# Initial counts for the weight-slot and down-projection semaphores, with the thresholds that use them restated

A Trainium2 kernel in raw Bass, reviewed for correctness before it was run.

## The reference

~~~python
import jax, jax.numpy as jnp
from jax import lax
import numpy as np
D_MODEL = 1024
BATCH = 1
SEQ = 512
DEPTH = 2
CHUNK = 64
N_META = 16
WINDOW = 128
WINDOW_CHUNKS = WINDOW // CHUNK
HEAD_DIM = 64
ATTN_WIDTH = D_MODEL // 2
N_Q_HEADS = ATTN_WIDTH // HEAD_DIM
N_KV_HEADS = max(1, N_Q_HEADS // 4)
GQA_GROUP = N_Q_HEADS // N_KV_HEADS
KV_WIDTH = N_KV_HEADS * HEAD_DIM
ROPE_THETA = 10000.0
POOL_WIDTH = D_MODEL - ATTN_WIDTH
POOL_SIZES = (2, 4, 8, 16)
N_POOL_GROUPS = len(POOL_SIZES)
POOL_GROUP = POOL_WIDTH // N_POOL_GROUPS
IN_WIDTH = ATTN_WIDTH + 2 * KV_WIDTH + POOL_WIDTH
MIX_WIDTH = ATTN_WIDTH + POOL_WIDTH
D_FF = ((8 * D_MODEL // 3 + 127) // 128) * 128
CONV_WIDTH = 3
EPS = 1e-6
NEG_INF = -1e30
kernel_name = "hymba_swa_sink_pool_convffn"
def rms_norm(x, g):
    xf = x.astype(jnp.float32)
    y = xf * lax.rsqrt(jnp.mean(xf * xf, axis=-1, keepdims=True) + EPS)
    return (y * g.astype(jnp.float32)).astype(x.dtype)
def rope_tables(length):
    inv = 1.0 / (ROPE_THETA ** (jnp.arange(0, HEAD_DIM, 2, dtype=jnp.float32) / HEAD_DIM))
    ang = jnp.arange(length, dtype=jnp.float32)[:, None] * inv[None, :]
    return jnp.cos(ang), jnp.sin(ang)
def apply_rope(x, cos, sin):
    xf = x.astype(jnp.float32)
    x1, x2 = jnp.split(xf, 2, axis=-1)
    c = cos[None, :, None, :]
    s = sin[None, :, None, :]
    return jnp.concatenate([x1 * c - x2 * s, x2 * c + x1 * s], axis=-1).astype(x.dtype)
def sink_softmax(s, sink):
    sk = sink.astype(jnp.float32)[..., None]
    m = jnp.maximum(jnp.max(s, axis=-1, keepdims=True), sk)
    p = jnp.exp(s - m)
    return p / (jnp.sum(p, axis=-1, keepdims=True) + jnp.exp(sk - m))
def window_stack(t, n_chunks):
    tp = jnp.pad(t, ((0, 0), (WINDOW_CHUNKS - 1, 0), (0, 0), (0, 0), (0, 0)))
    return jnp.concatenate([tp[:, i:i + n_chunks] for i in range(WINDOW_CHUNKS)], axis=2)
def sliding_sink_attention(q, k, v, sinks):
    B, L = q.shape[:2]
    nc = (L - N_META) // CHUNK
    sk = sinks.reshape(N_KV_HEADS, GQA_GROUP)
    km, vm = k[:, :N_META], v[:, :N_META]
    qm = q[:, :N_META].reshape(B, N_META, N_KV_HEADS, GQA_GROUP, HEAD_DIM)
    s_m = jnp.einsum('bqkgd,bmkd->bqkgm', qm, km, preferred_element_type=jnp.float32)
    p_m = sink_softmax(s_m, sk).astype(v.dtype)
    o_m = jnp.einsum('bqkgm,bmkd->bqkgd', p_m, vm).reshape(B, N_META, N_Q_HEADS * HEAD_DIM)
    qr = q[:, N_META:].reshape(B, nc, CHUNK, N_KV_HEADS, GQA_GROUP, HEAD_DIM)
    kr = k[:, N_META:].reshape(B, nc, CHUNK, N_KV_HEADS, HEAD_DIM)
    vr = v[:, N_META:].reshape(B, nc, CHUNK, N_KV_HEADS, HEAD_DIM)
    kw = window_stack(kr, nc)
    vw = window_stack(vr, nc)
    s_meta = jnp.einsum('bcqkgd,bmkd->bcqkgm', qr, km, preferred_element_type=jnp.float32)
    s_win = jnp.einsum('bcqkgd,bcnkd->bcqkgn', qr, kw, preferred_element_type=jnp.float32)
    chunk_idx = jnp.arange(nc)[:, None]
    back = jnp.repeat(jnp.arange(WINDOW_CHUNKS - 1, -1, -1), CHUNK)[None, :]
    valid = (chunk_idx - back) >= 0
    s_win = jnp.where(valid[None, :, None, None, None, :], s_win, NEG_INF)
    p = sink_softmax(jnp.concatenate([s_meta, s_win], axis=-1), sk).astype(v.dtype)
    o_r = (jnp.einsum('bcqkgm,bmkd->bcqkgd', p[..., :N_META], vm)
           + jnp.einsum('bcqkgn,bcnkd->bcqkgd', p[..., N_META:], vw))
    o_r = o_r.reshape(B, nc * CHUNK, N_Q_HEADS * HEAD_DIM)
    return jnp.concatenate([o_m, o_r], axis=1)
def multiscale_pool(u, w_pool, scale):
    B, L = u.shape[:2]
    uf = u.astype(jnp.float32).reshape(B, L, N_POOL_GROUPS, POOL_GROUP)
    cs = jnp.cumsum(uf, axis=1)
    t = jnp.arange(L)
    outs = []
    for gi, w in enumerate(POOL_SIZES):
        c = cs[:, :, gi]
        prev = jnp.pad(c, ((0, 0), (w, 0), (0, 0)))[:, :L]
        cnt = jnp.minimum(t + 1, w).astype(jnp.float32)[None, :, None]
        outs.append((c - prev) / cnt - uf[:, :, gi])
    pooled = jnp.stack(outs, axis=2).astype(u.dtype)
    y = jnp.einsum('blgc,gcd->blgd', pooled, w_pool).reshape(B, L, POOL_WIDTH)
    return y * scale
def causal_dwconv(h, w, b):
    L = h.shape[1]
    hp = jnp.pad(h, ((0, 0), (CONV_WIDTH - 1, 0), (0, 0)))
    y = b
    for i in range(CONV_WIDTH):
        y = y + hp[:, i:i + L] * w[i]
    return y
def setup_inputs(seed: int = 0) -> dict:
    key = jax.random.key(seed)
    ks = jax.random.split(key, 17)
    def nrm(k, shape, scale):
        return scale * jax.random.normal(k, shape, jnp.float32)
    return {
        "x": nrm(ks[0], (BATCH, SEQ, D_MODEL), 1.0),
        "meta_tokens": nrm(ks[1], (N_META, D_MODEL), 1.0),
        "attn_norm_g": 1.0 + nrm(ks[2], (DEPTH, D_MODEL), 0.02),
        "w_in": nrm(ks[3], (DEPTH, D_MODEL, IN_WIDTH), D_MODEL ** -0.5),
        "q_norm_g": 1.0 + nrm(ks[4], (DEPTH, HEAD_DIM), 0.02),
        "k_norm_g": 1.0 + nrm(ks[5], (DEPTH, HEAD_DIM), 0.02),
        "sinks": nrm(ks[6], (DEPTH, N_Q_HEADS), 0.5),
        "w_pool": nrm(ks[7], (DEPTH, N_POOL_GROUPS, POOL_GROUP, POOL_GROUP), POOL_GROUP ** -0.5),
        "pool_scale": 1.0 + nrm(ks[8], (DEPTH, POOL_WIDTH), 0.02),
        "w_out": nrm(ks[9], (DEPTH, MIX_WIDTH, D_MODEL), MIX_WIDTH ** -0.5),
        "ffn_norm_g": 1.0 + nrm(ks[10], (DEPTH, D_MODEL), 0.02),
        "w_gate": nrm(ks[11], (DEPTH, D_MODEL, D_FF), D_MODEL ** -0.5),
        "w_up": nrm(ks[12], (DEPTH, D_MODEL, D_FF), D_MODEL ** -0.5),
        "conv_w": nrm(ks[13], (DEPTH, CONV_WIDTH, D_FF), CONV_WIDTH ** -0.5),
        "conv_b": nrm(ks[14], (DEPTH, D_FF), 0.01),
        "w_down": nrm(ks[15], (DEPTH, D_FF, D_MODEL), D_FF ** -0.5),
    }
def reference(x, meta_tokens, attn_norm_g, w_in, q_norm_g, k_norm_g, sinks, w_pool,
              pool_scale, w_out, ffn_norm_g, w_gate, w_up, conv_w, conv_b, w_down):
    B = x.shape[0]
    meta = jnp.broadcast_to(meta_tokens.astype(x.dtype)[None], (B, N_META, x.shape[-1]))
    h = jnp.concatenate([meta, x], axis=1)
    L = h.shape[1]
    cos, sin = rope_tables(L)
    q_scale = HEAD_DIM ** -0.5
    splits = [ATTN_WIDTH, ATTN_WIDTH + KV_WIDTH, ATTN_WIDTH + 2 * KV_WIDTH]
    for l in range(DEPTH):
        xn = rms_norm(h, attn_norm_g[l])
        proj = xn @ w_in[l]
        q, k, v, u = jnp.split(proj, splits, axis=-1)
        q = q.reshape(B, L, N_Q_HEADS, HEAD_DIM)
        k = k.reshape(B, L, N_KV_HEADS, HEAD_DIM)
        v = v.reshape(B, L, N_KV_HEADS, HEAD_DIM)
        q = apply_rope(rms_norm(q, q_norm_g[l]), cos, sin) * q_scale
        k = apply_rope(rms_norm(k, k_norm_g[l]), cos, sin)
        attn = sliding_sink_attention(q, k, v, sinks[l])
        pool = multiscale_pool(u, w_pool[l], pool_scale[l])
        h = h + jnp.concatenate([attn, pool], axis=-1) @ w_out[l]
        xn = rms_norm(h, ffn_norm_g[l])
        g = causal_dwconv(xn @ w_gate[l], conv_w[l], conv_b[l])
        h = h + (jax.nn.gelu(g, approximate=False) * (xn @ w_up[l])) @ w_down[l]
    return h[:, N_META:]
_drawn_inputs = setup_inputs
def setup_inputs(seed=0):
    import zlib
    import numpy as np
    out = dict(_drawn_inputs(seed))
    spreads = {}
    factors = {'attn_norm_g': 3.397,
     'q_norm_g': 8.0,
     'k_norm_g': 8.0,
     'sinks': 8.0,
     'pool_scale': 3.806,
     'ffn_norm_g': 2.938,
     'conv_b': 8.0}
    for name, (base, spread) in spreads.items():
        noise = np.random.default_rng([zlib.crc32(name.encode()), seed]).standard_normal(out[name].shape)
        drawn = base * np.exp(spread * noise) if base else spread * noise
        out[name] = __import__('jax').numpy.asarray(drawn.astype(out[name].dtype))
    for name, factor in factors.items():
        out[name] = (out[name] * factor).astype(out[name].dtype)
    return out
~~~

## The kernel before

This version passed the check below.

Parts that the change does not touch are left out, as marked.

~~~python
import concourse.bass as bass
from concourse import mybir
from contextlib import ExitStack
D_MODEL, SEQ, DEPTH = 1024, 512, 2
CHUNK, N_META, HEAD_DIM = 64, 16, 64
N_Q_HEADS, N_KV_HEADS = 8, 2
ATTN_WIDTH = N_Q_HEADS * HEAD_DIM
KV_WIDTH = N_KV_HEADS * HEAD_DIM
POOL_WIDTH = D_MODEL - ATTN_WIDTH
POOL_SIZES = (2, 4, 8, 16)
IN_WIDTH = ATTN_WIDTH + 2 * KV_WIDTH + POOL_WIDTH
D_FF = ((8 * D_MODEL // 3 + 127) // 128) * 128
EPS = 1e-6
ROPE_THETA = 10000.0
P = 128
L = N_META + SEQ
HALF = L // 2
KT = D_MODEL // P
FT = D_FF // P
FI = FT // 2
UC = 2 * P
PAD = max(POOL_SIZES)
NCH = SEQ // CHUNK
NB = NCH + 1
NKEY = N_META + 2 * CHUNK
NWIN = NCH - 1
U_KV, U_U, U_Q, U_POOL, U_OUT = 0, 1, 3, 5, 6
U_FFN = U_OUT + D_MODEL // UC
U_DOWN = U_FFN + 2 * FI
DOWN_K = [(0, 8), (8, 16), (16, FT)]
UNITS = U_DOWN + len(DOWN_K) * (D_MODEL // UC)
R_AG, R_FG, R_PS, R_CW = 0, KT, 2 * KT, 2 * KT + 4
R_CB = R_CW + 3 * FT
R_QG, R_KG = R_CB + FT, R_CB + FT + 1
NPAR = R_KG + 1
C_ID, C_BLK, C_ONE, C_CNT, C_COS, C_SIN = 0, P, 2 * P, 3 * P, 3 * P + 4 * PAD, 3 * P + 4 * PAD + L
NCONST = C_SIN + L
class Psum:
    PROLOGUE = [3, 2, 2, 2]
    def __init__(self):
# ... lines 41 to 45 left out
        order += [("scores", 0), ("probs_T", 1), ("heads", 2)] * NB
        order += [(f"out{t}", (3 + t) % 4) for t in range(KT)] + [("ffn_norm", 3)]
        order += [("gate0", 0), ("gate1", 1), ("up0", 2), ("up1", 3)] * FI
        order += [(f"down{t}", t % 4) for t in range(KT)]
        for name, slot in order:
            self.at.setdefault(name, (slot, self.uses[slot]))
            self.uses[slot] += 1
    def slot(self, name):
        return self.at[name][0]
    def before(self, name, layer, turn=0):
        slot, n = self.at[name]
        return layer * self.uses[slot] + turn + (self.PROLOGUE[slot] + n)
    def before_last_layer(self, name, layer):
        slot, n = self.at[name]
        return layer * self.uses[slot] + (self.PROLOGUE[slot] + n - self.uses[slot])
def build_trunk(nc, x, meta_tokens, attn_norm_g, w_in, q_norm_g, k_norm_g, sinks, w_pool, pool_scale,
                w_out, ffn_norm_g, w_gate, w_up, conv_w, conv_b, w_down, const, out):
    f32, f32r = mybir.dt.float32, mybir.dt.float32r
    ALU, ACT, AX = mybir.AluOpType, mybir.ActivationFunctionType, mybir.AxisListType
    ps = Psum()
    with ExitStack() as ctx:
        def sb(stack, name, shape, dt=f32):
            return stack.enter_context(nc.sbuf_tensor(name, shape, dt))
        def sem(name):
            return ctx.enter_context(nc.semaphore(name))
        h = sb(ctx, "h", [P, KT, L])
        x_hi = sb(ctx, "x_hi", [P, KT, L], f32r)
        x_lo = sb(ctx, "x_lo", [P, KT, L], f32r)
        raw = [sb(ctx, f"raw{s}", [P, 8, UC]) for s in range(2)]
        w_hi = [sb(ctx, f"w_hi{s}", [P, 8, UC], f32r) for s in range(2)]
# ... lines 76 to 91 left out
        with ExitStack() as sc:
# ... lines 93 to 102 left out
            pool_lo = sb(sc, "pool_lo", [P, 4, L], f32r)
            mix_hi = sb(sc, "mix_hi", [P, KT, L], f32r)
            mix_lo = sb(sc, "mix_lo", [P, KT, L], f32r)
            head = sb(sc, "head", [P, 2, L])
            head_sq = sb(sc, "head_sq", [P, L])
# ... lines 108 to 136 left out
        slot = [ctx.enter_context(nc.psum_tensor(f"slot{s}", [P, 2, 512], f32)) for s in range(4)]
        def halves(s):
            return slot[s][:, :, 0:HALF]
        def tok(ap):
            return ap.rearrange("p (a t) -> p a t", a=2)
        x_loaded = [sem(f"x_loaded{t}") for t in range(SEQ // P)]
        meta_loaded, const_loaded, par_loaded = sem("meta_loaded"), sem("const_loaded"), sem("par_loaded")
        sink_loaded = sem("sink_loaded")
        raw_loaded = [sem("raw_loaded0"), sem("raw_loaded1")]
        hi_split = [sem("hi_split0"), sem("hi_split1")]
        lo_split = [sem("lo_split0"), sem("lo_split1")]
        down_used = sem("down_used")
        filled = [sem(f"filled{s}") for s in range(4)]
        evac = [sem(f"evac{s}") for s in range(4)]
        eps_ready = sem("eps_ready")
        par_ready = sem("par_ready")
        xhi_ready, xlo_ready = sem("xhi_ready"), sem("xlo_ready")
        sumsq_ready = sem("sumsq_ready")
        run_ready = sem("run_ready")
        pooled_ready = sem("pooled_ready")
        phi_ready, plo_ready = sem("phi_ready"), sem("plo_ready")
        headsq_ready = sem("headsq_ready")
        headn_ready = sem("headn_ready")
        rotc_ready = sem("rotc_ready")
        rots_ready = sem("rots_ready")
        q_ready = sem("q_ready")
        k_ready = sem("k_ready")
        qk_staged, v_staged = sem("qk_staged"), sem("v_staged")
        nm_ready = sem("nm_ready")
        probs_ready = sem("probs_ready")
        mixhi_ready = sem("mixhi_ready")
        tap2_ready = sem("tap2_ready")
        conv_ready = sem("conv_ready")
        gelu_ready = sem("gelu_ready")
        m_ready = sem("m_ready")
        mhi_ready, mlo_ready = sem("mhi_ready"), sem("mlo_ready")
        dve_par, dve_in, dve_attn, dve_ffn = sem("dve_par"), sem("dve_in"), sem("dve_attn"), sem("dve_ffn")
        pool_sq, pool_run, pool_rot = sem("pool_sq"), sem("pool_run"), sem("pool_rot")
        y_ready, y_stored = [sem("y_ready0"), sem("y_ready1")], [sem("y_stored0"), sem("y_stored1")]
        MIX = 4 + NB
        class Chain:
            def __init__(self, eng, semaphore, turn, per):
                self.eng, self.sem, self.base, self.per, self.n = eng, semaphore, turn * per, per, 0
            def link(self, ins):
                self.n += 1
                ins.then_inc(self.sem, 1)
                self.eng.wait_ge(self.sem, self.base + self.n)
            def close(self):
                assert self.n == self.per, (self.n, self.per)
        def slot_turn(l, unit, pairs=0):
            return l * (UNITS // 2) + pairs + unit // 2
        def unit_rows(unit):
            if unit == U_POOL:
                return 2
            if unit >= U_DOWN:
                a, b = DOWN_K[(unit - U_DOWN) % 3]
                return b - a
            return 8
        def last_user_done(l, unit, i=0):
            old = unit - 2
            if old < 0:
                if old + UNITS == UNITS - 1:
                    name = f"down{KT - 1}"
                    return filled[ps.slot(name)], ps.before_last_layer(name, l) + 1
                return down_used, l * KT
            if old >= U_DOWN:
                j, n = divmod(old - U_DOWN, 3)
                if n < 2:
                    return down_used, l * KT + (2 * j + n + 1)
                name = f"down{2 * j + 1}"
            elif old >= U_FFN:
                name = "gate1" if old == U_FFN else "up1"
            elif old >= U_OUT:
                name = f"out{2 * (old - U_OUT) + 1}"
            else:
                name = {0: "v", 1: "u1", 2: "u3", 3: "q1", 4: "q3", 5: "pool3"}[old]
            return filled[ps.slot(name)], ps.before(name, l, i) + 1
        def split_hi(act, l, unit, i=0):
            s, t, nk = unit % 2, slot_turn(l, unit, i), unit_rows(unit)
            act.wait_ge(*last_user_done(l, unit, i))
            act.wait_ge(raw_loaded[s], t * 32 + 32)
            nc.scalar.activation(w_hi[s][:, 0:nk], raw[s][:, 0:nk], ACT.Copy).then_inc(hi_split[s], 1)
        def split_lo(dve, l, unit, i=0):
            s, t, nk = unit % 2, slot_turn(l, unit, i), unit_rows(unit)
            dve.wait_ge(hi_split[s], t + 1)
            nc.vector.tensor_tensor(w_lo[s][:, 0:nk], raw[s][:, 0:nk], w_hi[s][:, 0:nk].bitcast(f32),
                                    ALU.subtract).then_inc(lo_split[s], 1)
        def h_from_layer_before(l, k):
            name = f"down{k}"
            return evac[ps.slot(name)], ps.before_last_layer(name, l) + 1
        def blocks(weights):
            return weights.rearrange("(k p) c -> p k c", p=P)
        block = ctx.enter_context(nc.Block())
        @block.sync
        def _(sp):
            for t in range(SEQ // P):
                sp.dma_start(x_in[:, t], x[0, t * P:(t + 1) * P, :]).then_inc(x_loaded[t], 16)
            def load(l, unit, src, i=0):
                s, n = unit % 2, unit_rows(unit)
                parts = [(raw[s][:, a:a + n // 2], src[:, a:a + n // 2]) for a in (n // 2, 0)]
                sp.wait_ge(lo_split[s], slot_turn(l, unit, i))
                for dst, part in parts:
                    sp.dma_start(dst, part).then_inc(raw_loaded[s], 16)
            with sp.Fori(0, DEPTH) as l:
                win, wo, wd = blocks(w_in[l]), blocks(w_out[l]), blocks(w_down[l])
                wg, wu = blocks(w_gate[l]), blocks(w_up[l])
                load(l, U_KV, win[:, :, ATTN_WIDTH:ATTN_WIDTH + UC])
                for j in range(2):
                    c = ATTN_WIDTH + 2 * KV_WIDTH + j * UC
                    load(l, U_U + j, win[:, :, c:c + UC])
                for j in range(2):
                    load(l, U_Q + j, win[:, :, j * UC:(j + 1) * UC])
                s = U_POOL % 2
                sp.wait_ge(lo_split[s], slot_turn(l, U_POOL))
                flat = w_pool.rearrange("l g c d -> (l g c) d")
                for g in range(2):
                    rows = flat[bass.ds(l * (4 * P) + g * (2 * P), 2 * P)]
                    sp.dma_start(raw[s][:, g].rearrange("p (g d) -> p g d", g=2),
                                 rows.rearrange("(g c) d -> c g d", g=2)).then_inc(raw_loaded[s], 16)
                for j in range(D_MODEL // UC):
                    load(l, U_OUT + j, wo[:, :, j * UC:(j + 1) * UC])
                with sp.Fori(0, FI) as i:
                    load(l, U_FFN, wg[:, :, bass.ds(i * UC, UC)], i)
                    load(l, U_FFN + 1, wu[:, :, bass.ds(i * UC, UC)], i)
                for j in range(D_MODEL // UC):
                    for n, (a, b) in enumerate(DOWN_K):
                        load(l, U_DOWN + 3 * j + n, wd[:, a:b, j * UC:(j + 1) * UC])
            for t in range(SEQ // P):
                sp.wait_ge(y_ready[t % 2], t // 2 + 1)
                sp.dma_start(out[0, t * P:(t + 1) * P, :], y_out[:, t % 2]).then_inc(y_stored[t % 2], 16)
            for s in range(2):
                sp.wait_ge(y_stored[s], 16 * (SEQ // P // 2))
        @block.tensor
        def _(pe):
            def open_slot(name, l, turn=0):
                s = ps.slot(name)
                pe.wait_ge(evac[s], ps.before(name, l, turn))
                return s
            def dense(s, ws, col, rows, a_hi, a_lo, first=True, last=True, ready=None):
                for n, (r, k) in enumerate(rows):
                    if ready is not None:
                        ready(k)
                    end = last and n == len(rows) - 1
                    cols = slice(col, col + P)
                    for w, a in ((w_hi, a_hi), (w_hi, a_lo), (w_lo, a_hi)):
                        for half in range(2):
                            ins = nc.tensor.matmul(slot[s][:, half, 0:HALF], w[ws][:, r, cols],
                                                   a[:, k, half * HALF:(half + 1) * HALF],
                                                   start=first and n == 0 and w is w_hi and a is a_hi,
                                                   stop=end and w is w_lo)
                return ins
            def column_mean(name, l, weights, src, semaphore, count):
                s = open_slot(name, l)
                pe.wait_ge(semaphore, count)
                for half in range(2):
                    ins = nc.tensor.matmul(slot[s][:, half, 0:HALF], weights, src[:, half * HALF:(half + 1) * HALF],
                                           start=True, stop=True)
                ins.then_inc(filled[s], 1)
            pe.wait_ge(const_loaded, 16)
            pe.wait_ge(par_loaded, 16 * 11)
            for l in range(DEPTH):
                ins = nc.tensor.transpose(slot[0][:, l, 0:NPAR], par_in[:, l, :], ident[0:NPAR, 0:NPAR])
            ins.then_inc(filled[0], 1)
            pe.wait_ge(meta_loaded, 16)
            for k in range(KT):
                s, feat = k % 4, slice(k * P, (k + 1) * P)
                if s == 0:
                    pe.wait_ge(evac[0], 1 + k // 4)
                elif k >= 4:
                    pe.wait_ge(evac[s], 1)
                nc.tensor.transpose(slot[s][:, 0, 0:N_META], meta_in[:, feat], ident[0:N_META, 0:N_META])
                for t in range(SEQ // P):
                    if k == 0:
                        pe.wait_ge(x_loaded[t], 16)
                    dst = slot[s][:, 0, N_META + t * P:N_META + (t + 1) * P] if t < 3 else slot[s][:, 1, 0:P]
                    ins = nc.tensor.transpose(dst, x_in[:, t, feat], ident)
                ins.then_inc(filled[s], 1)
            eight = [(k, k) for k in range(KT)]
            with pe.Fori(0, DEPTH) as l:
                def project(name, unit, ready=None):
                    c = 0 if name in ("k", "u0", "u2", "q0", "q2") else 1
                    s = open_slot(name, l)
                    if c == 0:
                        pe.wait_ge(lo_split[unit % 2], slot_turn(l, unit) + 1)
                    dense(s, unit % 2, c * P, eight, x_hi, x_lo, ready=ready).then_inc(filled[s], 1)
                def head_mean(name, e):
                    column_mean(name, l, block_mean, head_sq, headsq_ready, l * 5 + (e + 1))
                project("k", U_KV, ready=lambda k: pe.wait_ge(xlo_ready, l * (2 * KT) + (k + 1)))
                column_mean("attn_norm", l, all_mean, sumsq, sumsq_ready, l * 2 + 1)
                project("v", U_KV)
                project("u0", U_U)
                s = open_slot("v_T", l)
                pe.wait_ge(evac[ps.slot("v")], ps.before("v", l) + 1)
                flat = slot[s][:].rearrange("p a t -> p (a t)")
                for w in range(NWIN):
                    t0 = N_META + w * CHUNK
                    nc.tensor.transpose(flat[:, w * P:(w + 1) * P], v_T[:, t0:t0 + P], ident)
                nc.tensor.transpose(flat[0:N_META, NWIN * P:(NWIN + 1) * P], v_T[:, 0:N_META], ident)\
                  .then_inc(filled[s], 1)
                project("u1", U_U)
                head_mean("k_sq", 0)
                project("u2", U_U + 1)
                project("u3", U_U + 1)
                project("q0", U_Q)
                project("q1", U_Q)
                head_mean("q0_sq", 1)
                project("q2", U_Q + 1)
                head_mean("q1_sq", 2)
                project("q3", U_Q + 1)
                head_mean("q2_sq", 3)
                def pool_map(g):
                    s = open_slot(f"pool{g}", l)
                    if g == 0:
                        pe.wait_ge(lo_split[U_POOL % 2], slot_turn(l, U_POOL) + 1)
                    pe.wait_ge(plo_ready, l * 4 + (g + 1))
                    dense(s, U_POOL % 2, (g % 2) * P, [(g // 2, g)], pool_hi, pool_lo).then_inc(filled[s], 1)
                pool_map(0)
                pool_map(1)
                head_mean("q3_sq", 4)
                pool_map(2)
                pool_map(3)
                def scores(b, nk):
                    s = open_slot("scores", l, b)
                    pe.wait_ge(qk_staged, l * NB + b + 1)
                    for t in range(4):
                        j2, kv = divmod(t, 2)
                        part = slice(j2 * HEAD_DIM, (j2 + 1) * HEAD_DIM)
                        ins = nc.tensor.matmul(slot[s][:, t // 2, (t % 2) * nk:(t % 2 + 1) * nk],
                                               q_blk[part, 2 * kv:2 * kv + 2, :], k_blk[part, kv, 0:nk],
                                               start=True, stop=True)
                    ins.then_inc(filled[s], 1)
                def probs_T(b, nk):
                    s = open_slot("probs_T", l, b)
                    pe.wait_ge(probs_ready, l * NB + b + 1)
                    for t in range(4):
                        ins = nc.tensor.transpose(slot[s][0:N_META, 1, t * P:(t + 1) * P],
                                                  probs[:, t, 0:N_META], ident)
                        if nk > N_META:
                            ins = nc.tensor.transpose(slot[s][0:nk - N_META, 0, t * P:(t + 1) * P],
                                                      probs[:, t, N_META:nk], ident)
                    ins.then_inc(filled[s], 1)
                def heads(b, nk):
                    s = open_slot("heads", l, b)
                    if nk > N_META:
                        pe.wait_ge(v_staged, l * (NB - 1) + b)
                    pt = ps.slot("probs_T")
                    pe.wait_ge(evac[pt], ps.before("probs_T", l, b) + 1)
                    for t in range(4):
                        j2, kv = divmod(t, 2)
                        dst = slot[s][j2 * HEAD_DIM:(j2 + 1) * HEAD_DIM, 0, kv * P:(kv + 1) * P]
                        dims = slice(kv * HEAD_DIM, (kv + 1) * HEAD_DIM)
                        ins = nc.tensor.matmul(dst, v_meta[:, dims], probs_meta[:, t * P:(t + 1) * P],
                                               start=True, stop=nk == N_META)
                        if nk > N_META:
                            n = nk - N_META
                            ins = nc.tensor.matmul(dst, v_blk[0:n, dims], probs_win[0:n, t * P:(t + 1) * P],
                                                   start=False, stop=True)
                    ins.then_inc(filled[s], 1)
                scores(0, N_META)
                scores(1, N_META + CHUNK)
                probs_T(0, N_META)
                heads(0, N_META)
                scores(2, NKEY)
                probs_T(1, N_META + CHUNK)
                heads(1, N_META + CHUNK)
                with pe.Fori(0, NB - 3) as i:
                    scores(i + 3, NKEY)
                    probs_T(i + 2, NKEY)
                    heads(i + 2, NKEY)
                probs_T(NB - 1, NKEY)
                heads(NB - 1, NKEY)
                rows = [(k, k) for k in (4, 5, 6, 7, 0, 1, 2, 3)]
                with pe.Fori(0, 2) as i:
                    for name, turn in (("pool0", 0), ("pool1", 0), ("pool2", 0), ("pool3", 0), ("heads", NB - 1)):
                        pe.wait_ge(evac[ps.slot(name)], ps.before(name, l, turn) + 1)
                    for t in range(4):
                        s, unit = open_slot(f"out{t}", l, i), U_OUT + t // 2
                        if t % 2 == 0:
                            pe.wait_ge(lo_split[unit % 2], slot_turn(l, unit, i) + 1)
                        dense(s, unit % 2, (t % 2) * P, rows, mix_hi, mix_lo).then_inc(filled[s], 1)
                pe.wait_ge(xlo_ready, l * (2 * KT) + 2 * KT)
                column_mean("ffn_norm", l, all_mean, sumsq, sumsq_ready, l * 2 + 2)
                with pe.Fori(0, FI) as i:
                    for n, name in enumerate(("gate0", "gate1", "up0", "up1")):
                        s, unit = open_slot(name, l, i), U_FFN + n // 2
                        if n % 2 == 0:
                            pe.wait_ge(lo_split[unit % 2], slot_turn(l, unit, i) + 1)
                        dense(s, unit % 2, (n % 2) * P, eight, x_hi, x_lo).then_inc(filled[s], 1)
                with pe.Fori(0, 2) as i:
                    for j in range(2):
                        for n, (a, b) in enumerate(DOWN_K):
                            unit = U_DOWN + 3 * j + n
                            for c in range(2):
                                name = f"down{2 * j + c}"
                                s = open_slot(name, l, i) if n == 0 else ps.slot(name)
                                if c == 0:
                                    pe.wait_ge(lo_split[unit % 2], slot_turn(l, unit, i * 3) + 1)
                                    pe.wait_ge(mlo_ready, l * FT + b)
                                ins = dense(s, unit % 2, c * P, [(k - a, k) for k in range(a, b)],
                                            m_hi, m_lo, first=n == 0, last=n == 2)
                                if n == 2:
                                    ins.then_inc(filled[s], 1)
                                elif c == 1:
                                    ins.then_inc(down_used, 1)
            for s in range(4):
                pe.wait_ge(evac[s], ps.PROLOGUE[s] + DEPTH * ps.uses[s])
            for t in range(SEQ // P):
                t0 = N_META + t * P
                for k in range(KT):
                    ins = nc.tensor.transpose(slot[t][:, k // 4, (k % 4) * P:(k % 4 + 1) * P], h[:, k, t0:t0 + P], ident)
                ins.then_inc(filled[t], 1)
        @block.gpsimd
        def _(pool):
            def sum_squares(turn, tile_ready):
                ch = Chain(pool, pool_sq, turn, 2 * KT - 2)
                for k in range(KT):
                    pool.wait_ge(*tile_ready(k))
                    if k == 0:
                        ch.link(nc.gpsimd.tensor_tensor(sumsq[:], h[:, k], h[:, k], ALU.mult))
                        continue
                    ch.link(nc.gpsimd.tensor_tensor(sq[:], h[:, k], h[:, k], ALU.mult))
                    add = nc.gpsimd.tensor_tensor(sumsq[:], sumsq[:], sq[:], ALU.add)
                    if k < KT - 1:
                        ch.link(add)
                    else:
                        add.then_inc(sumsq_ready, 1)
                ch.close()
            with pool.Fori(0, DEPTH) as l:
                sum_squares(l * 2, lambda k: h_from_layer_before(l, k))
                pads = Chain(pool, pool_run, l, 1)
                nc.gpsimd.memset(u_sb[:, :, 0:PAD], 0.0)
                nc.gpsimd.memset(run_a[:, 0:PAD], 0.0)
                pads.link(nc.gpsimd.memset(run_b[:, 0:PAD], 0.0))
                steps = Chain(pool, pool_rot, l, 10 + 4)
                def head_squares(e, name):
                    pool.wait_ge(evac[ps.slot(name)], ps.before(name, l) + 1)
                    if e > 0:
                        pool.wait_ge(headn_ready, l * 5 + e)
                    nc.gpsimd.tensor_tensor(head_sq[:], head[:, e % 2], head[:, e % 2], ALU.mult)\
                      .then_inc(headsq_ready, 1)
                def head_cos(e):
                    pool.wait_ge(headn_ready, l * 5 + (e + 1))
                    if e == 0:
                        nc.gpsimd.tensor_tensor(rot_c[:], head[:, 0], cos, ALU.mult).then_inc(rotc_ready, 1)
                        return
                    if e == 1:
                        pool.wait_ge(k_ready, l + 1)
# ... lines 484 to 529 left out
        def _(act):
            act.dma_start(cst[:], const).then_inc(const_loaded, 16)
            by_row = "l (r p) -> r l p"
            for src, r, n in ((attn_norm_g, R_AG, KT), (ffn_norm_g, R_FG, KT), (pool_scale, R_PS, 4),
                              (conv_b, R_CB, FT), (conv_w[:, 0], R_CW, FT), (conv_w[:, 1], R_CW + FT, FT),
                              (conv_w[:, 2], R_CW + 2 * FT, FT)):
# ... lines 536 to 555 left out
            with act.Fori(0, DEPTH) as l:
                split_hi(act, l, 0)
                act.wait_ge(par_ready, l * 2 + 2)
                for k in range(KT):
                    gain_hi(k, h_from_layer_before(l, k), R_AG)
                split_hi(act, l, 1)
# ... lines 562 to 616 left out
                    act.wait_ge(filled[hd], ps.before("heads", l, b) + 1)
                    src = slot[hd][:, 0, 0:4 * CHUNK].rearrange("p (t q) -> p t q", t=4)[:, :, 0:nq]
                    nc.scalar.activation(mix_hi[:, 0:4, bass.ds(t0, nq)], src, ACT.Copy).then_inc(mixhi_ready, 1)
                exps(0, N_META)
                probs_out(0, N_META)
                exps(1, N_META + CHUNK)
                heads_hi(0, 0, N_META)
                probs_out(1, N_META + CHUNK)
                exps(2, NKEY)
                heads_hi(1, N_META, CHUNK)
                probs_out(2, NKEY)
                with act.Fori(0, NB - 3) as i:
                    exps(i + 3, NKEY)
                    heads_hi(i + 2, i * CHUNK + (N_META + CHUNK), CHUNK)
                    probs_out(i + 3, NKEY)
                heads_hi(NB - 1, N_META + (NCH - 1) * CHUNK, CHUNK)
                for j in range(4):
                    if j < 3:
                        split_hi(act, l, U_OUT + 2 + j)
                    for k in (2 * j, 2 * j + 1):
                        gain_hi(k, (evac[ps.slot(f"out{k}")], ps.before(f"out{k}", l) + 1), R_FG)
                split_hi(act, l, U_OUT + 5)
                root("ffn_norm", l, rstd)
                with act.Fori(0, FI) as i:
                    for c in range(2):
                        g = ps.slot(f"gate{c}")
                        act.wait_ge(evac[g], ps.before(f"gate{c}", l, i) + 1)
                        nc.scalar.activation(conv[c][:], gate[c][:, 2:], ACT.Identity, bias=cpar[:, 3, c:c + 1],
                                             scale=cpar[:, 2, c:c + 1]).then_inc(tap2_ready, 1)
                    split_hi(act, l, U_FFN + 2, i)
                    for c in range(2):
                        act.wait_ge(conv_ready, l * FT + i * 2 + (c + 1))
                        nc.scalar.activation(conv[c][:], conv[c][:], ACT.Gelu).then_inc(gelu_ready, 1)
                    split_hi(act, l, U_FFN + 3, i)
                    for c in range(2):
                        act.wait_ge(m_ready, l * FT + i * 2 + (c + 1))
                        nc.scalar.activation(m_hi[:, bass.ds(i * 2 + c, 1)].rearrange("p a t -> p (a t)"),
                                             up[c][:], ACT.Copy).then_inc(mhi_ready, 1)
                for unit in range(U_DOWN + 2, UNITS):
                    split_hi(act, l, unit)
            for t in range(0, SEQ // P, 2):
                act.wait_ge(filled[t], ps.PROLOGUE[t] + ps.uses[t] * DEPTH + 1)
                if t > 0:
                    act.wait_ge(y_stored[0], 8 * t)
                nc.scalar.activation(y_out[:, 0], slot[t][:].rearrange("p a t -> p (a t)"), ACT.Copy)\
                  .then_inc(y_ready[0], 1)
        @block.vector
        def _(dve):
            nc.vector.memset(eps[:], EPS).then_inc(eps_ready, 1)
            dve.wait_ge(filled[0], 1)
            nc.vector.tensor_copy(par_all[:], slot[0][:, :, 0:NPAR]).then_inc(evac[0], 1)
            dve.wait_ge(evac[0], 1)
            dve.wait_ge(sink_loaded, 16 * 2 * DEPTH)
            prep = Chain(dve, dve_par, 0, 2)
            prep.link(nc.vector.tensor_scalar(sink_all[:].rearrange("p l (j kv) -> p l j kv", j=2),
                                              sink_in[:].rearrange("p l kv j -> p l j kv"), -1.0, None, ALU.mult))
            prep.link(nc.vector.tensor_scalar(par_all[:, :, R_QG:R_QG + 1], par_all[:, :, R_QG:R_QG + 1],
                                              float(HEAD_DIM) ** -0.5, None, ALU.mult))
            for k in range(KT):
                s, cut = k % 4, N_META + 3 * P
                dve.wait_ge(filled[s], k // 4 + (2 if s == 0 else 1))
                nc.vector.tensor_copy(h[:, k, 0:cut], slot[s][:, 0, 0:cut])
                nc.vector.tensor_copy(h[:, k, cut:L], slot[s][:, 1, 0:P]).then_inc(evac[s], 1)
            def gain_lo(k, count, row):
                dve.wait_ge(xhi_ready, count)
                nc.vector.scalar_tensor_tensor(x_lo[:, k], h[:, k], par[:, row + k:row + k + 1],
                                               x_hi[:, k].bitcast(f32), ALU.mult, ALU.subtract)\
                  .then_inc(xlo_ready, 1)
            with dve.Fori(0, DEPTH) as l:
                nc.vector.tensor_copy(par[:], par_all[:, bass.ds(l, 1)].rearrange("p a r -> p (a r)"))\
                  .then_inc(par_ready, 1)
                nc.vector.tensor_copy(nsink[:], sink_all[:, bass.ds(l, 1)].rearrange("p a r -> p (a r)"))\
                  .then_inc(par_ready, 1)
                chain = Chain(dve, dve_in, l, 8)
                split_lo(dve, l, 0)
                dve.wait_ge(par_ready, l * 2 + 2)
                for k in range(KT):
                    gain_lo(k, l * (2 * KT) + (k + 1), R_AG)
                split_lo(dve, l, 1)
                def inverse_rms(name):
                    dve.wait_ge(evac[ps.slot(name)], ps.before(name, l) + 1)
                    chain.link(nc.vector.reciprocal(rinv[:], rstd[:]))
                def scaled(name, dst, turn=0):
                    s = ps.slot(name)
                    dve.wait_ge(filled[s], ps.before(name, l, turn) + 1)
                    nc.vector.tensor_tensor(tok(dst), halves(s), tok(rinv[:]), ALU.mult).then_inc(evac[s], 1)
                def head_tile(e):
                    if e >= 3:
                        dve.wait_ge(q_ready, l * 4 + (e - 2))
                    scaled("k" if e == 0 else f"q{e - 1}", head[:, e % 2])
                def rotate(e):
                    tile, row = head[:, e % 2], R_KG if e == 0 else R_QG
                    name = "k_sq" if e == 0 else f"q{e - 1}_sq"
                    dve.wait_ge(evac[ps.slot(name)], ps.before(name, l) + 1)
                    chain.link(nc.vector.reciprocal(head_rstd[:], head_rstd[:]))
                    nc.vector.scalar_tensor_tensor(tile, tile, par[:, row:row + 1], head_rstd[:],
                                                   ALU.mult, ALU.mult).then_inc(headn_ready, 1)
# ... lines 714 to 719 left out
                    if e > 0:
                        ins.then_inc(rots_ready, 1)
                        return
                    chain.link(ins)
                    dve.wait_ge(rotc_ready, l + 1)
# ... lines 725 to 833 left out
                for j in range(4):
# ... lines 835 to 838 left out
                    for k in (2 * j, 2 * j + 1):
                        gain_lo(k, l * (2 * KT) + (KT + k + 1), R_FG)
                split_lo(dve, l, U_OUT + 5)
                inverse_rms("ffn_norm")
# ... lines 843 to 882 left out
def constant_table():
# ... lines 884 to 898 left out
    table[:, C_SIN:C_SIN + L] = np.sin(angle)[feature] * sign[:, None]
    return table
_INS = ["x", "meta_tokens", "attn_norm_g", "w_in", "q_norm_g", "k_norm_g", "sinks", "w_pool", "pool_scale",
        "w_out", "ffn_norm_g", "w_gate", "w_up", "conv_w", "conv_b", "w_down"]
def kernel(**inputs):
# ... lines 904 to 908 left out
    for name in _INS:
        a = _np.ascontiguousarray(inputs[name])
        arrays[f"in_{name}"] = a
        args.append(nc.dram_tensor(f"in_{name}", a.shape, mybir.dt.from_np(a.dtype), kind="ExternalInput").ap())
    table = constant_table()
    arrays["const_table"] = table
    args.append(nc.dram_tensor("const_table", table.shape, mybir.dt.float32, kind="ExternalInput").ap())
    args.append(nc.dram_tensor("out", (1, SEQ, D_MODEL), mybir.dt.float32, kind="ExternalOutput").ap())
    build_trunk(nc, *args)
    result = _run(nc, [arrays], core_ids=[0])
    return result.results[0]["out"]
~~~

## The change

The two `lo_split` semaphores and `down_used` now start from one count, posted by the engine that owns each: the Vector engine for `lo_split`, the Tensor engine for `down_used`. That count stands for "the slot is free at the start", so the first load and the first split wait on a real increment and not on a threshold of zero. Every wait on these three semaphores moves up by one, so each buffer is handed over at the same point as before.

~~~diff
--- before.py
+++ after.py
@@ -197,13 +197,13 @@
             if old < 0:
                 if old + UNITS == UNITS - 1:
                     name = f"down{KT - 1}"
                     return filled[ps.slot(name)], ps.before_last_layer(name, l) + 1
-                return down_used, l * KT
+                return down_used, l * KT + 1
             if old >= U_DOWN:
                 j, n = divmod(old - U_DOWN, 3)
                 if n < 2:
-                    return down_used, l * KT + (2 * j + n + 1)
+                    return down_used, l * KT + (2 * j + n + 2)
                 name = f"down{2 * j + 1}"
             elif old >= U_FFN:
                 name = "gate1" if old == U_FFN else "up1"
             elif old >= U_OUT:
@@ -233,9 +233,9 @@
                 sp.dma_start(x_in[:, t], x[0, t * P:(t + 1) * P, :]).then_inc(x_loaded[t], 16)
             def load(l, unit, src, i=0):
                 s, n = unit % 2, unit_rows(unit)
                 parts = [(raw[s][:, a:a + n // 2], src[:, a:a + n // 2]) for a in (n // 2, 0)]
-                sp.wait_ge(lo_split[s], slot_turn(l, unit, i))
+                sp.wait_ge(lo_split[s], slot_turn(l, unit, i) + 1)
                 for dst, part in parts:
                     sp.dma_start(dst, part).then_inc(raw_loaded[s], 16)
             with sp.Fori(0, DEPTH) as l:
                 win, wo, wd = blocks(w_in[l]), blocks(w_out[l]), blocks(w_down[l])
@@ -246,9 +246,9 @@
                     load(l, U_U + j, win[:, :, c:c + UC])
                 for j in range(2):
                     load(l, U_Q + j, win[:, :, j * UC:(j + 1) * UC])
                 s = U_POOL % 2
-                sp.wait_ge(lo_split[s], slot_turn(l, U_POOL))
+                sp.wait_ge(lo_split[s], slot_turn(l, U_POOL) + 1)
                 flat = w_pool.rearrange("l g c d -> (l g c) d")
                 for g in range(2):
                     rows = flat[bass.ds(l * (4 * P) + g * (2 * P), 2 * P)]
                     sp.dma_start(raw[s][:, g].rearrange("p (g d) -> p g d", g=2),
@@ -291,8 +291,9 @@
                 for half in range(2):
                     ins = nc.tensor.matmul(slot[s][:, half, 0:HALF], weights, src[:, half * HALF:(half + 1) * HALF],
                                            start=True, stop=True)
                 ins.then_inc(filled[s], 1)
+            pe.sem_inc(down_used, 1)
             pe.wait_ge(const_loaded, 16)
             pe.wait_ge(par_loaded, 16 * 11)
             for l in range(DEPTH):
                 ins = nc.tensor.transpose(slot[0][:, l, 0:NPAR], par_in[:, l, :], ident[0:NPAR, 0:NPAR])
@@ -316,9 +317,9 @@
                 def project(name, unit, ready=None):
                     c = 0 if name in ("k", "u0", "u2", "q0", "q2") else 1
                     s = open_slot(name, l)
                     if c == 0:
-                        pe.wait_ge(lo_split[unit % 2], slot_turn(l, unit) + 1)
+                        pe.wait_ge(lo_split[unit % 2], slot_turn(l, unit) + 2)
                     dense(s, unit % 2, c * P, eight, x_hi, x_lo, ready=ready).then_inc(filled[s], 1)
                 def head_mean(name, e):
                     column_mean(name, l, block_mean, head_sq, headsq_ready, l * 5 + (e + 1))
                 project("k", U_KV, ready=lambda k: pe.wait_ge(xlo_ready, l * (2 * KT) + (k + 1)))
@@ -346,9 +347,9 @@
                 head_mean("q2_sq", 3)
                 def pool_map(g):
                     s = open_slot(f"pool{g}", l)
                     if g == 0:
-                        pe.wait_ge(lo_split[U_POOL % 2], slot_turn(l, U_POOL) + 1)
+                        pe.wait_ge(lo_split[U_POOL % 2], slot_turn(l, U_POOL) + 2)
                     pe.wait_ge(plo_ready, l * 4 + (g + 1))
                     dense(s, U_POOL % 2, (g % 2) * P, [(g // 2, g)], pool_hi, pool_lo).then_inc(filled[s], 1)
                 pool_map(0)
                 pool_map(1)
@@ -411,17 +412,17 @@
                         pe.wait_ge(evac[ps.slot(name)], ps.before(name, l, turn) + 1)
                     for t in range(4):
                         s, unit = open_slot(f"out{t}", l, i), U_OUT + t // 2
                         if t % 2 == 0:
-                            pe.wait_ge(lo_split[unit % 2], slot_turn(l, unit, i) + 1)
+                            pe.wait_ge(lo_split[unit % 2], slot_turn(l, unit, i) + 2)
                         dense(s, unit % 2, (t % 2) * P, rows, mix_hi, mix_lo).then_inc(filled[s], 1)
                 pe.wait_ge(xlo_ready, l * (2 * KT) + 2 * KT)
                 column_mean("ffn_norm", l, all_mean, sumsq, sumsq_ready, l * 2 + 2)
                 with pe.Fori(0, FI) as i:
                     for n, name in enumerate(("gate0", "gate1", "up0", "up1")):
                         s, unit = open_slot(name, l, i), U_FFN + n // 2
                         if n % 2 == 0:
-                            pe.wait_ge(lo_split[unit % 2], slot_turn(l, unit, i) + 1)
+                            pe.wait_ge(lo_split[unit % 2], slot_turn(l, unit, i) + 2)
                         dense(s, unit % 2, (n % 2) * P, eight, x_hi, x_lo).then_inc(filled[s], 1)
                 with pe.Fori(0, 2) as i:
                     for j in range(2):
                         for n, (a, b) in enumerate(DOWN_K):
@@ -429,9 +430,9 @@
                             for c in range(2):
                                 name = f"down{2 * j + c}"
                                 s = open_slot(name, l, i) if n == 0 else ps.slot(name)
                                 if c == 0:
-                                    pe.wait_ge(lo_split[unit % 2], slot_turn(l, unit, i * 3) + 1)
+                                    pe.wait_ge(lo_split[unit % 2], slot_turn(l, unit, i * 3) + 2)
                                     pe.wait_ge(mlo_ready, l * FT + b)
                                 ins = dense(s, unit % 2, c * P, [(k - a, k) for k in range(a, b)],
                                             m_hi, m_lo, first=n == 0, last=n == 2)
                                 if n == 2:
@@ -661,8 +662,10 @@
                 nc.scalar.activation(y_out[:, 0], slot[t][:].rearrange("p a t -> p (a t)"), ACT.Copy)\
                   .then_inc(y_ready[0], 1)
         @block.vector
         def _(dve):
+            for s in range(2):
+                dve.sem_inc(lo_split[s], 1)
             nc.vector.memset(eps[:], EPS).then_inc(eps_ready, 1)
             dve.wait_ge(filled[0], 1)
             nc.vector.tensor_copy(par_all[:], slot[0][:, :, 0:NPAR]).then_inc(evac[0], 1)
             dve.wait_ge(evac[0], 1)
~~~

## The check

The check is the build for the chip, then a run in the instruction-level simulator with its race detector on. The run must end, and the outputs must be finite and agree with the reference within bounds. The ways it can end:

A. it passes
B. a data race: two accesses to the same memory (SBUF, PSUM or DRAM) that nothing orders, a PSUM bank conflict among them
C. a semaphore race: a wait that different increments can meet, or an increment or clear that is not ordered with a wait and can change what the wait sees
D. deadlock or hang: instructions wait on each other for ever, whether the build finds the cycle, the simulator stops, or the run times out
E. NaN or inf turns up in an output or on the way
F. wrong values: finite, but they differ from the reference by more than the check allows
G. a read of memory that was never written or still holds another tile's data, or an access out of bounds
H. the build refuses the kernel: no space, an operand or instruction that the hardware rules do not allow, or a check of the builder such as low-precision accumulation
I. the chip stops the program with an error

## The review, before the run

The change touches three semaphores. They guard `raw[s]`, `w_hi[s]` and `w_lo[s]`. The main risk is a wait whose threshold did not move with the base, which would let a buffer be reused one turn early.

**Constants.** D_FF is 2816, so FT = 22 and FI = 11. U_FFN = 10, U_DOWN = 32 and UNITS = 44. Each slot therefore has 22 turns per layer.

**`lo_split[s]`, writers.** `dve.sem_inc(lo_split[s], 1)` is the first thing on the Vector queue, before any wait. After it come only the `split_lo` increments, one per turn. The final count is 1 + 44 = 45.

**`lo_split[s]`, the loader.**
- `load` waits `slot_turn(l, unit, i) + 1`, and the hand-written pool load waits `slot_turn(l, U_POOL) + 1`.
- At turn t this means the base plus t finished splits, so the previous reader of `raw[s]` is done.
- The first load waits for 1. `split_lo` for turn 0 cannot supply it, because it needs `hi_split`, which needs `raw_loaded`, which needs this load. Only the initial increment can meet that wait.

**`lo_split[s]`, the Tensor engine.** Five sites wait: `project`, `pool_map`, the `out` loop, the FFN loop and the `down` loop. All five now add 2.
- FFN at l=1, i=10: 22+10+5+2 = 39, the base plus the 38th split, which is turn 37.
- `down` at l=1, i=1, j=1, n=2: unit 37 with 3 extra pairs gives turn 22+3+18 = 43. The wait is 45, equal to the final count, so it is reachable and not early.
- `out` at i=1, unit 6: turn l*22+4, which is unit 8. This is correct.

**`down_used`, writers.** `pe.sem_inc(down_used, 1)` precedes every Tensor wait. After it come `n < 2` and `c == 1` increments: 2 per j, 2 j, 2 trips, which is 8 = KT per layer.

**`down_used`, readers.** The only reader is `last_user_done`.
- Unit 34, old 32 (j=0, n=0): waits l*8+2, the base plus the first increment.
- Unit 43, old 41 (j=3, n=0): waits l*8+8, the base plus the seventh.
- Unit 0 of the next layer, old slot user 42 (j=3, n=1): waits 8(l)+1 with l already advanced, so 9 at l=1, the base plus the eighth.
- Unit 1 uses `filled` of `down7` and is untouched.

**Ordering of the increments.** A sequencer operation does not wait for earlier engine work (the Trainium skill, "PSUM — Partial Sum Buffer"). That would matter for a `sem_inc` placed after work it claims to cover. Here both stand at the head of their queues and claim nothing except that the slots are empty. All later increments come from the same engine and are issued after it. For `lo_split` they also depend on it through the load. No wait can be met by a different set of increments.

**Deadlock.** The new edges are Sync on the Vector head and Scalar on the Tensor head. Neither head waits on anything, so no cycle appears.

**`w_hi` and `w_lo` reuse.** `split_hi` still waits on the last Tensor user through `last_user_done`. `split_lo` follows `hi_split`. Both edges are the same as before.

**Untouched.** Shapes, dtypes, PSUM start/stop flags, arithmetic and slot counting in `Psum` are unchanged. The new loop variable `s` in the Vector body is assigned again before each use. Register expressions plus a constant were already used in waits.

**Least trust.** The listing leaves lines out, and a `lo_split` wait hidden there would now be one too weak. The only engines that read the weight buffers are Scalar, Vector and Tensor, with Sync as the writer of `raw[s]`. Scalar gates through `last_user_done`, and the Vector engine's `split_lo` follows that gate through `hi_split`, so neither needs such a wait. A second, smaller doubt is whether the race detector accepts a bare `sem_inc` alongside engine-attached increments. Program order settles this.

Chances: A 87%, B 1%, C 5%, D 2%, E 0.5%, F 1%, G 0.5%, H 2.5%, I 0.5%.

Forecast: A

## The result

The version passed the check.

## Which parts matter

Each of these was run through the same check:

- the change without its part at lines 250 to 295 (from `sp.wait_ge(lo_split[s], slot_turn(l, U_POOL))`) of the kernel before: deadlocked ("DeadlockException: Deadlock detected! / simulate(): machine quiescent with 8 timeline(s) still parked — deadlock: /   core 0 I-2397: parked on SemWait { wait: SyncWait { sync_type: semaphore, id: 119, ant_name: Some("evac0"), wait_mode: sem_ge_reg, wait_value: None, wait_reg: Some("Pool_tmp_2394") }, receive_overhead_ns: 35 }")
- the change without its part at lines 320 to 350 (from `pe.wait_ge(lo_split[unit % 2], slot_turn(l, unit) + 1)`) of the kernel before: failed with a data race ("RaceCondition: Single-core race (core 0) / READ(w_hi1) without proper synchronization with prior op WRITE(w_hi1) which is Activation instruction #27, but this READ is only synchronized with Activation instructions through #26. / Prior Instruction I-2750 : ACT Activation wait:S[raw_loaded1]>=R[Activation_tmp_2711] out=[dt.float32r@w_hi1_set:[[2048, 128], [1, 2048]]] in=[dt.float32@raw1_set:[[2048, 128], [1, 2048]], 0, 1, 0] func=ActivationFunctionType.Copy  update:S[hi_split1]++1")
- the change without its part at lines 415 to 423 (from `pe.wait_ge(lo_split[unit % 2], slot_turn(l, unit, i) + 1)`) of the kernel before: failed with a data race ("RaceCondition: Single-core race (core 0) / READ(w_hi0) without proper synchronization with prior op WRITE(w_hi0) which is Activation instruction #122, but this READ is only synchronized with Activation instructions through #121. / Prior Instruction I-2957 : ACT Activation wait:S[raw_loaded0]>=R[Activation_tmp_2954] out=[dt.float32r@w_hi0_set:[[2048, 128], [1, 2048]]] in=[dt.float32@raw0_set:[[2048, 128], [1, 2048]], 0, 1, 0] func=ActivationFunctionType.Copy  update:S[hi_split0]++1")

## Why

The change is a uniform shift: three semaphores start one higher, and every visible threshold on them rises by one. It holds because no wait shown was left on the old base. Three runs with a part left out show what a mismatch does.

**The `down_used` head start.** `last_user_done` now returns `down_used, l * KT + 1` for unit 0. At l=0 the first `split_hi(act, l, 0)` waits for 1, and `pe.sem_inc(down_used, 1)` supplies it ahead of every Tensor wait.

The run without lines 250 to 295 drops that increment, together with the raised wait of the pool load, and it deadlocked. In code order, the Scalar engine stops at `split_hi(act, l, 0)`, the first call in its layer loop. The Vector engine stops in `split_lo(dve, l, 0)`, which waits on `hi_split`. The Tensor engine stops in `project("k", U_KV, ...)`, which needs `lo_split[0]` at 2. The only remaining increments of `down_used` are in the `down` loop, later in the Tensor code. So Scalar waits for Tensor, and Tensor waits through Vector for Scalar.

The printed waiter, on `evac0` with register `Pool_tmp_2394`, is on the Pool side. It is best read as a victim. Which Pool wait it is cannot be counted from the text, and the other seven parked timelines are not named.

**The Tensor waits in `project` and `pool_map`.** Turn t is ready at the base plus t + 1 splits, which is `slot_turn(l, unit) + 2`. With the old `+ 1`, turn 0 is met by the Vector engine's head increment alone, and turn t by the splits of earlier turns. The run without lines 320 to 350 ended in a race on `w_hi1`. The read was ordered only through Activation instruction #26 and the write was #27, so the read was not ordered after the split that fills the slot. Instruction #26 need not be a split: in the code, `split_hi(act, l, 1)` follows the `gain_hi` calls. The report names slot 1. Slot 0's first read has a second guard: `project("k", ...)` also waits on `xlo_ready`, and those increments follow `split_lo(dve, l, 0)` on the Vector queue. That explains why slot 1 is named, but no run isolates it.

**The Tensor waits of the `out` and FFN loops.** The run without lines 415 to 423 leaves both at `+ 1`. It raced on `w_hi0`, #122 against #121. The report does not say which loop the read belongs to, and the two waits were not dropped separately.

**The loader.** Turn t of `load` waits `slot_turn(l, unit, i) + 1`, the base plus t finished splits, so `raw[s]` has been read by the split before. Had it kept the old threshold, turn 1 would need only 1, which the head increment meets, and the load could overwrite `raw[s]` before the split of turn 0 was done (not run).

**The rest of `last_user_done`.** Unit 34 waits `l * KT + 2`, the base plus the first increment of the layer. With the old `n + 1` at l=0 it would wait for 1 and pass on the head increment, letting `w_hi[0]` be replaced while the `down` matmuls read it (not run).

**Totals.** `lo_split` ends at 1 + 44 = 45 per slot. The last `down` wait is 22 + 3 + 18 + 2 = 45, so it is reachable and not early.

**What is not settled.** The pool load's own `+ 1` was dropped only together with `pe.sem_inc`, so the deadlock hides its effect. The `down` loop's `+ 2`, the wait in `load`, the two returns in `last_user_done` and `dve.sem_inc` were not left out in any run.

## On a chip

A simulator pass does not show what the three semaphores hold when the kernel starts on a chip: every threshold counts from zero plus one initial increment, as the code is written, and nothing shown settles the starting value. The Trainium skill's "PSUM — Partial Sum Buffer" says a sequencer-only increment does not signal completion of earlier engine work. From the code, that does not hurt here, because both `sem_inc` calls stand at the head of their queues and vouch for no earlier work.

## The review in hindsight

The forecast of A was right. The step that decided it was listing every waiter shown on each shifted semaphore, not only those near the new increments: "Five sites wait: `project`, `pool_map`, the `out` loop, the FFN loop and the `down` loop. All five now add 2." The left-out runs bear out two groups of those sites: with the old thresholds the Tensor engine's read of a weight slot is not ordered after the Activation write that fills it.

The check of the final value, "The wait is 45, equal to the final count, so it is reachable and not early", covered the other direction for that wait, a threshold above the final count.

The review also showed that the loader's first wait cannot be met by a later split. It noted that the Tensor and Vector queue heads wait on nothing. The first left-out run shows the other side of that: without the head increment of `down_used`, by the trace above, the kernel cannot get past its first weight split.

No real flaw shows. The review did not work out what each un-raised threshold would do, but its forecast did not need that.

## What to carry to other kernels

When a semaphore's starting count is moved, list every wait on it across all engines and restate each threshold, for the first turn and for the last. A wait left on the old base can be met one producer step early: two runs here ended in a race on a weight buffer, with the read not ordered after the write that fills it. A raised threshold without its initial increment can stop the kernel at the first handover, and the waiter that the tool prints may be far downstream of the missing increment.
